# A change to a kernel

A Trainium2 kernel in Tile. Each change is traced through the code before it is run; then its result is given, and at the end why.

## The inputs

From the reference program:

~~~python
D_MODEL = 1024
BATCH = 1
SEQ = 256
DEPTH = 2
N_MIXERS = 2
N_HEADS = 16
HEAD_DIM = D_MODEL // N_HEADS
MOBA_BLOCK = 256
MOBA_TOPK = 3
Q_CHUNK = 32
ROPE_THETA = 10000.0
CONV_WIDTH = 3
D_FF = 2816
RMS_EPS = 1e-6
NEG_INF = -1e30
N_CONV_LAYERS = (DEPTH + 1) // 2
N_ATTN_LAYERS = DEPTH // 2
DEPTH_2 = 1
HEAD_DIM_2 = 64
Q_BLOCK = 128
EPS = 1e-6
NEG = -1e30
FORCE_SCORE = 1e4
SB_HEADS = 8
SB_W = SB_HEADS * HEAD_DIM_2
NSA_HEADS = 8
NSA_GROUPS = 2
NSA_HPG = NSA_HEADS // NSA_GROUPS
NSA_W = NSA_HEADS * HEAD_DIM_2
NSA_KV_W = NSA_GROUPS * HEAD_DIM_2
CMP_LEN = 32
CMP_STRIDE = 16
SEL_BLOCK = 64
SEL_TOPN = 4
WINDOW = 256
HGRN_HEADS = 4
HGRN_DK = 128
HGRN_DV = 128
HGRN_K_W = HGRN_HEADS * HGRN_DK
HGRN_V_W = HGRN_HEADS * HGRN_DV
HGRN_CHUNK = 64
N_BRANCH = 3
IN_SPLITS = (SB_W, SB_W, SB_W, NSA_W, 6 * NSA_KV_W, 3 * NSA_HEADS, HGRN_K_W, HGRN_K_W, HGRN_V_W, HGRN_V_W, N_BRANCH * D_MODEL)
IN_WIDTH = sum(IN_SPLITS)
PEER_HEADS = 8
PEER_NKEYS = 128
PEER_TOPK = 16
def setup_inputs(seed=0):
    out = dict(first_inputs(seed))
    for name, value in second_inputs(seed + 1).items():
        if name != "x":
            out[name + "_2"] = value
    return out
def setup_inputs(seed=0):
    import zlib
    import numpy as np
    out = dict(_drawn_inputs(seed))
    spreads = {}
    factors = {'ffn_norm': 3.174,
     'norm_mix_2': 6.92,
     'norm_ffn_2': 64.0,
     'nsa_cmp_pe_2': 31.928,
     'hgrn_norm_2': 24.224,
     'norm_final_2': 8.1}
    for name, (base, spread) in spreads.items():
        noise = np.random.default_rng([zlib.crc32(name.encode()), seed]).standard_normal(out[name].shape)
        drawn = base * np.exp(spread * noise) if base else spread * noise
        out[name] = jnp.asarray(drawn.astype(out[name].dtype))
    for name, factor in factors.items():
        out[name] = (out[name] * factor).astype(out[name].dtype)
    return out
~~~

## The kernel

This version passes the check below. Parts that the changes do not touch are left out, as marked.

~~~python
from collections import deque
from contextlib import ExitStack
import numpy as np
import concourse.bass as bass
import concourse.tile as tile
from concourse import mybir
from concourse._compat import with_exitstack
F32 = mybir.dt.float32
F32R = mybir.dt.float32r
BF16 = mybir.dt.bfloat16
I32 = mybir.dt.int32
U32 = mybir.dt.uint32
# ... lines 13 to 16 left out
P = 128
T = 256
D = 1024
NK = D // P
# ... lines 21 to 28 left out
def _weights(inp):
# ... lines 30 to 32 left out
    def cols(w, name, order, per=8):
        kpb = 8 // per
# ... lines 35 to 52 left out
    qk = [np.concatenate([64 * (4 * a + h) + 32 * x + half for h in range(4)]) for a in range(4) for x in range(2)]
# ... lines 54 to 63 left out
    hq, hf, hi, hg = (c[2840 + 512 * i:2840 + 512 * (i + 1)] for i in range(4))
# ... lines 65 to 106 left out
def _constants():
# ... lines 108 to 115 left out
    put("ident", np.eye(P))
# ... lines 117 to 124 left out
    put("sb_one", -np.ones((P, P)))
# ... lines 126 to 173 left out
class Stream:
    def __init__(self, nc, w, names, raw, hl, ahead=2):
        self.nc, self.w, self.names, self.raw, self.hl = nc, w, names, raw, hl
# ... lines 177 to 181 left out
            t = self.raw.tile([P, D], F32, name="raw")
# ... lines 183 to 185 left out
    def _split(self, upto):
        nc = self.nc
        while self.n_split < min(upto, len(self.names)):
            b = self.n_split
            self._load(b + RAW)
            raw = self.r.pop(b)
            hi = self.hl.tile([P, D], F32R, name="hi")
            lo = self.hl.tile([P, D], F32R, name="lo")
            nc.scalar.activation(hi, raw, AF.Copy)
# ... lines 195 to 197 left out
    def get(self, name):
# ... lines 199 to 202 left out
        return self.s.pop(b)
class K:
# ... lines 205 to 229 left out
    def bank(self):
        return self.ps.tile([P, 512], F32, name="bank", tag="bank", bufs=8)
    def later(self, fn, cost, key=None):
        self.queue.append((fn, cost, key))
    def pop(self):
        fn, cost, key = self.queue.popleft()
        fn()
        self.done.add(key)
        return cost
    def need(self, key):
        while key not in self.done:
            self.credit -= self.pop()
    def pump(self, credit):
        self.credit = min(self.credit + credit, 2 * credit)
        while self.credit > 0:
            if self.queue:
                self.credit -= self.pop()
            elif self.fill:
                try:
                    self.credit -= next(self.fill[0])
                except StopIteration:
                    self.fill.pop(0)
# ... lines 252 to 256 left out
    def mm3(self, out, wh, wl, xh, xl, start, stop):
        mm = self.nc.tensor.matmul
        mm(out, wh, xh, start=start, stop=False, skip_group_check=True)
        mm(out, wh, xl, start=False, stop=False, skip_group_check=True)
        mm(out, wl, xh, start=False, stop=stop, skip_group_check=True)
    def lin(self, name, nm, nk, xh, xl, kpb=1, hooks=None, need=None, credit=1.45):
        acc = [self.bank() for _ in range((nm + 1) // 2)]
        outs = [acc[m // 2][:, (m % 2) * T:(m % 2 + 1) * T] for m in range(nm)]
        for kb in range(nk // kpb):
            hi, lo = self.W.get(name)
            for j in range(kpb):
                k = kb * kpb + j
                if need:
                    self.need(need(k))
                for m in range(nm):
                    c = slice((j * nm + m) * P, (j * nm + m + 1) * P)
                    self.mm3(outs[m], hi[:, c], lo[:, c], xh(k), xl(k), k == 0 and m % 2 == 0, k == nk - 1)
            if hooks and kb in hooks:
                hooks[kb]()
            self.pump(credit)
        return acc
    def lin_tok(self, name, xh, xl, w=512, nch=2, hooks=None, credit=1.45):
        acc = [[self.bank() for _ in range(nch)] for _ in range(2)]
        for k in range(NK):
            hi, lo = self.W.get(name)
            for tt in range(2):
                ts = slice(tt * P, (tt + 1) * P)
                for ch in range(nch):
                    c = slice(ch * 512, ch * 512 + w)
                    o = acc[tt][ch][:, :w]
                    mm = self.nc.tensor.matmul
                    mm(o, xh(k)[:, ts], hi[:, c], start=k == 0, stop=False, skip_group_check=True)
                    mm(o, xl(k)[:, ts], hi[:, c], start=False, stop=False, skip_group_check=True)
                    mm(o, xh(k)[:, ts], lo[:, c], start=False, stop=k == NK - 1, skip_group_check=True)
            if hooks and k in hooks:
                hooks[k]()
            self.pump(credit)
        return acc
    def split(self, hi, lo, src):
        self.nc.scalar.activation(hi, src, AF.Copy)
        self.nc.vector.tensor_tensor(lo, src, hi.bitcast(F32), ALU.subtract)
    def residual(self, acc, g, hl=True, xh=None, xl=None):
        nc = self.nc
        xh, xl = (self.xh, self.xl) if xh is None else (xh, xl)
        sq = self.sq = self.sqp.tile([P, NK, T], F32, name="sq")
        self.serial += 1
        serial = self.serial
        def one(m):
# ... lines 305 to 307 left out
            if hl:
                nc.scalar.activation(xh[:, m], x, AF.Copy, scale=g[:, m:m + 1])
                nc.vector.scalar_tensor_tensor(xl[:, m], x, g[:, m:m + 1], xh[:, m].bitcast(F32), ALU.mult, ALU.subtract)
            nc.scalar.activation(sq[:, m], x, AF.Square)
        for m in range(NK):
            self.later(lambda m=m: one(m), 0.75, ("x", m, serial))
        return lambda k: ("x", k, serial)
    def rstd(self, sq=None, pool=None, width=D, cols=T, tag="rstd"):
        nc = self.nc
        mm = nc.tensor.matmul
        n = cols // P
        if sq is None:
            self.need(("x", NK - 1, self.serial))
            s = self.small.tile([P, cols], F32, name="ssum")
            nc.vector.tensor_reduce(s, self.sq.rearrange("p m t -> p t m"), AX.X, ALU.add)
            sq = [s]
        b = self.bank()
        for t in range(n):
            for m, s in enumerate(sq):
                mm(b[:, t:t + 1], s[:, t * P:(t + 1) * P], self.ones[:, 0:1], start=t == 0 and m == 0, stop=m == len(sq) - 1, skip_group_check=True)
        v = self.small.tile([P, 8], F32, name="rs_v")[:, :n]
        w = self.small.tile([P, 8], F32, name="rs_w")[:, :n]
        r = (pool or self.small).tile([P, 8], F32, name=tag + "_t")[:, :n]
        nc.scalar.activation(w, b[:, :n], AF.Sqrt, bias=self.eps, scale=1.0 / width)
        nc.vector.tensor_scalar(v, b[:, :n], 1.0 / width, EPS, ALU.mult, ALU.add)
        nc.vector.reciprocal(r, w)
        nc.vector.tensor_tensor(v, v, r, ALU.mult)
        nc.vector.tensor_tensor(v, v, r, ALU.mult)
# ... lines 336 to 350 stand in the diff
        raw = ctx.enter_context(tc.tile_pool(name="raw", bufs=RAW, reuse_waits="tile"))
        hl = ctx.enter_context(tc.tile_pool(name="hl", bufs=3, reuse_waits="tile"))
        self.ps = ctx.enter_context(tc.tile_pool(name="ps", bufs=1, space=PSUM))
        self.pp = pp
        self.x = pp.tile([P, NK, T], F32, name="x")
# ... lines 356 to 363 left out
        self.ident = self.con_load(pp, "ident")
        self.ones = pp.tile([P, P], F32, name="ones")
        nc.gpsimd.memset(self.ones, 1.0)
        self.eps = pp.tile([P, 1], F32, name="eps")
        nc.gpsimd.memset(self.eps, EPS)
        self.xh = pp.tile([P, NK, T], F32R, name="xh")
        self.xl = pp.tile([P, NK, T], F32R, name="xl")
        with ExitStack() as c1:
            self.small = c1.enter_context(tc.tile_pool(name="small", bufs=2, reuse_waits="tile"))
            self.sqp = c1.enter_context(tc.tile_pool(name="sqp", bufs=1, reuse_waits="tile"))
            need = self.residual(None, self.vec("mix0"))
            acc = self.short_conv(need)
            need = self.residual(acc, self.vec("ffn0"))
            acc = self.ffn("fw0", need)
            need = self.residual(acc, self.vec("mix1"))
            acc = self.moba(need)
            need = self.residual(acc, self.vec("ffn1"))
            acc = self.ffn("fw1", need)
            acc = self.hybrid(acc)
        self.peer(acc)
    def short_conv(self, need):
        nc, tc = self.nc, self.tc
        xh, xl = (lambda k: self.xh[:, k]), (lambda k: self.xl[:, k])
        with ExitStack() as c:
            p = c.enter_context(tc.tile_pool(name="sc", bufs=1, reuse_waits="tile"))
            p2 = c.enter_context(tc.tile_pool(name="sc2", bufs=2, reuse_waits="tile"))
            taps = self.taps(p, "scw")
            cv = p.tile([P, NK, T + 2], F32, name="cv")
            nc.vector.memset(cv[:, :, 0:2], 0.0)
            y = p.tile([P, NK, T], F32, name="y")
            yh = p.tile([P, NK, T], F32R, name="yh")
# ... lines 395 to 401 stand in the diff
                cs = p2.tile([P, T], F32, name="cs")
                nc.vector.tensor_tensor(cs, b[:, :T], st["r2"], ALU.mult)
                nc.vector.tensor_tensor(cv[:, j, 2:], b[:, T:], cs, ALU.mult)
                w = [taps[:, t * NK + j:t * NK + j + 1] for t in range(3)]
                nc.scalar.activation(y[:, j], cv[:, j, 2:T + 2], AF.Copy, scale=w[2])
                nc.vector.scalar_tensor_tensor(y[:, j], cv[:, j, 1:T + 1], w[1], y[:, j], ALU.mult, ALU.add)
                nc.vector.scalar_tensor_tensor(y[:, j], cv[:, j, 0:T], w[0], y[:, j], ALU.mult, ALU.add)
            def gate(j, b):
                t = p2.tile([P, T], F32, name="t")
                nc.vector.tensor_tensor(t, b, st["r"], ALU.mult)
# ... lines 412 to 418 stand in the diff
            for j in range(NK):
                self.later(lambda j=j, b=acc[j // 2][:, (j % 2) * T:(j % 2 + 1) * T]: gate(j, b), 1.1, ("y", j))
            return self.lin("sc_out", 8, NK, lambda k: yh[:, k], lambda k: yl[:, k], need=lambda k: ("y", k))
    def ffn(self, fw, need):
        nc, tc = self.nc, self.tc
        xh, xl = (lambda k: self.xh[:, k]), (lambda k: self.xl[:, k])
        with ExitStack() as c:
            p = c.enter_context(tc.tile_pool(name="ff", bufs=1, reuse_waits="tile"))
            p2 = c.enter_context(tc.tile_pool(name="ff2", bufs=3, reuse_waits="tile"))
            NE = 8
            taps = self.taps(p, fw)
            ee = [p.tile([P, 2, T + 2], F32, name=f"e{i}") for i in range(NE)]
            for e in ee:
                nc.gpsimd.memset(e[:, :, 0:2], 0.0)
            ah = p.tile([P, NFF, T], F32R, name="ah")
            al = p.tile([P, NFF, T], F32R, name="al")
# ... lines 435 to 441 stand in the diff
            def conv(j, a):
                e = ee[j % NE]
                if a == 0:
                    ys[j] = p2.tile([P, 2, T], F32, name="y")
                y = ys[j]
                w = [taps[:, o:o + 1] for o in ((t * 2 + a) * NFF + j for t in range(3))]
                nc.scalar.activation(y[:, a], e[:, a, 2:], AF.Copy, scale=w[2])
# ... lines 449 to 452 left out
            def act(j):
                y = ys.pop(j)
                s = p2.tile([P, T], F32, name="s")
                nc.vector.tensor_tensor(s, y[:, 0], y[:, 1], ALU.mult)
# ... lines 457 to 463 stand in the diff
                    j = 4 * g + q
                    for a in range(2):
                        self.later(lambda j=j, a=a: conv(j, a), 0.8)
                    self.later(lambda j=j: act(j), 0.67, (fw, j))
            return self.lin("down", 8, NFF, lambda k: ah[:, k], lambda k: al[:, k], need=lambda k: (fw, k))
    def moba(self, need):
        nc, tc = self.nc, self.tc
        xh, xl = (lambda k: self.xh[:, k]), (lambda k: self.xl[:, k])
        H = 16
        with ExitStack() as c:
            p = c.enter_context(tc.tile_pool(name="mo", bufs=1, reuse_waits="tile"))
            p2 = c.enter_context(tc.tile_pool(name="mo2", bufs=2, reuse_waits="tile"))
# ... lines 476 to 479 left out
            k = p.tile([P, 4, 2, T], F32, name="k")
            v = p.tile([P, 2, D], F32, name="v")
            pt = p.tile([P, H, 384], F32, name="pt")
            oh = p.tile([P, NK, T], F32R, name="oh")
# ... lines 484 to 490 stand in the diff
            def rope(dst, a, b, cs, sn):
                ps = b.rearrange("p (x t) -> p x t", x=2)
                t1 = p2.tile([P, 2, T], F32, name="t1")
                t2 = p2.tile([P, 2, T], F32, name="t2")
                nc.vector.tensor_tensor(t1, ps, st[cs][:, None, :].to_broadcast([P, 2, T]), ALU.mult)
                nc.vector.tensor_tensor(t2, ps, st[sn][:, None, :].to_broadcast([P, 2, T]), ALU.mult)
                nc.vector.tensor_tensor(dst[:, a, 0], t1[:, 0], t2[:, 1], ALU.subtract)
                nc.vector.tensor_tensor(dst[:, a, 1], t1[:, 1], t2[:, 0], ALU.add)
            def scores(h):
                b = self.bank()
# ... lines 501 to 503 left out
                for o, qs, ke in ((b[:, 0:128], slice(0, 128), 128), (b[:, 128:384], slice(128, 256), 256)):
                    for x in range(2):
                        nc.tensor.matmul(o, qa[:, x, qs], ka[:, x, 0:ke], start=first, stop=x == 1, skip_group_check=True,
                                         tile_position=(rs.start, 0))
                        first = False
                return self.softmax_neg(p2, b, causal[:, 128:], causal)
            def transposes(h, pr):
                b = self.bank()
                for i in range(3):
                    nc.tensor.transpose(b[:, i * P:(i + 1) * P], pr[:, i * P:(i + 1) * P], self.ident)
                nc.scalar.activation(pt[:, h], b[:, :384], AF.Copy)
            def heads():
                pr = {}
                for h in range(H + 2):
                    if h < H:
                        self.need(("rope", h // 8))
                        pr[h] = scores(h)
                    if h >= 2:
# ... lines 522 to 528 stand in the diff
                    else:
                        self.later(lambda a=2 * g + i - 2, b=acc[i]: rope(k, a, b, "ck", "sk"), 1.9)
                self.later(lambda: None, 0, ("rope", g))
                if g == 0:
                    self.fill.append(heads())
            acc = self.lin_tok("v", xh, xl)
            for tt in range(2):
                for ch in range(2):
                    nc.scalar.activation(v[:, tt, ch * 512:(ch + 1) * 512], acc[tt][ch], AF.Copy, scale=st["rt"][:, tt:tt + 1])
            self.drain()
            for t in range(NK):
                if t % 2 == 0:
                    b = self.bank()
                o = b[:, (t % 2) * T:(t % 2 + 1) * T]
                for a in range(2):
# ... lines 544 to 546 left out
                    nc.tensor.matmul(oo, v[:, 0, hs], pt[:, h, 0:256], start=t % 2 == 0, stop=False, skip_group_check=True,
                                     tile_position=(0, 64 * a))
                    nc.tensor.matmul(oo[:, 128:], v[:, 1, hs], pt[:, h, 256:384], start=False, stop=True, skip_group_check=True,
# ... lines 550 to 552 left out
            return self.lin("o", 8, NK, lambda k: oh[:, k], lambda k: ol[:, k])
    def softmax_neg(self, pool, b, m0, m1, gate=None):
        nc = self.nc
        t = pool.tile([P, 384], F32, name="sm_t")
        st = pool.tile([P, 4], F32, name="sm_s")
        for i, (cs, m) in enumerate(((slice(0, 128), m0), (slice(128, 384), m1))):
            nc.vector.tensor_tensor_reduce(t[:, cs], b[:, cs], m, 1.0, 3e38, ALU.add, ALU.min, st[:, i:i + 1])
            nc.scalar.activation(t[:, cs], t[:, cs], AF.Exp, bias=st[:, i:i + 1], scale=-1.0, accum_out=st[:, 2 + i:3 + i])
        r = pool.tile([P, 2], F32, name="sm_r")
        nc.vector.reciprocal(r, st[:, 2:4])
# ... lines 563 to 567 left out
    def hybrid(self, acc):
        nc, tc = self.nc, self.tc
        xh, xl = (lambda k: self.xh[:, k]), (lambda k: self.xl[:, k])
        with ExitStack() as c:
            p = c.enter_context(tc.tile_pool(name="hy", bufs=1, reuse_waits="tile"))
            g = p.tile([P, NK], F32, name="g12")
            nc.vector.tensor_tensor(g, self.vec("final1"), self.vec("mix2"), ALU.mult)
# ... lines 575 to 581 stand in the diff
                        x = self.x[:, m]
                        nc.vector.scalar_tensor_tensor(x, x, self.vec("final1", m), st["r1"], ALU.mult, ALU.mult)
# ... lines 584 to 591 stand in the diff
                nc.vector.tensor_scalar(st["r8"], st["r"], 0.125, None, ALU.mult)
                st["rm8"] = p.tile([P, T], F32, name="r12m8")
                nc.vector.tensor_scalar(st["rm8"], st["r"], -0.125, None, ALU.mult)
                st["rt"] = p.tile([P, 2], F32, name="rt12")
                nc.vector.tensor_tensor(st["rt"], rt, st["r1t"], ALU.mult)
            def evac(dst, acc, r):
                self.later(lambda: nc.vector.tensor_tensor(dst, acc.rearrange("p (a t) -> p a t", a=2),
                                                           st[r][:, None, :].to_broadcast([P, 2, T]), ALU.mult), 0.6)
            def evac_tok(dst, acc, w=512):
                for tt in range(2):
                    self.later(lambda tt=tt: nc.scalar.activation(dst[:, tt], acc[tt][:, :w], AF.Copy, scale=st["rt"][:, tt:tt + 1]), 0.5)
            def fill(gen):
# ... lines 604 to 615 stand in the diff
            for i in range(4):
                evac((hf, hq)[i // 2][:, 2 * (i % 2):2 * (i % 2) + 2], acc[i], "r")
            self.later(lambda: self.hgrn_gates(p, hf, hq, hk), 3.0)
            acc = self.lin_tok("sbv_hi", xh, xl)
            sb_v = ps.tile([P, 2, 512], F32, name="sb_v")
# ... lines 621 to 624 left out
            fill(self.stick_breaking(sb_q, sb_k, sb_v, ob["sb"], psb))
            acc = self.lin("nsa", 8, NK, xh, xl)
# ... lines 627 to 629 left out
            evac(ns_q[:, 0:2], acc[0], "rm8")
            evac(ns_q[:, 2:4], acc[1], "rm8")
            evac(ns_k, acc[2], "r")
            evac(ns_c, acc[3], "r")
            hgg = p.tile([P, 4, T], F32, name="hgg")
            ns_v = p.tile([P, 2, 280], F32, name="ns_v")
            ga = [self.bank() for _ in range(2)]
            ta = [self.bank() for _ in range(2)]
            for k in range(NK):
                hi, lo = self.W.get("mix")
                for m in range(4):
                    cs = slice(m * P, (m + 1) * P)
                    self.mm3(ga[m // 2][:, (m % 2) * T:(m % 2 + 1) * T], hi[:, cs], lo[:, cs], xh(k), xl(k), k == 0 and m % 2 == 0, k == NK - 1)
                for tt in range(2):
                    ts = slice(tt * P, (tt + 1) * P)
                    o, cs = ta[tt][:, :280], slice(512, 792)
                    nc.tensor.matmul(o, xh(k)[:, ts], hi[:, cs], start=k == 0, stop=False, skip_group_check=True)
                    nc.tensor.matmul(o, xl(k)[:, ts], hi[:, cs], start=False, stop=False, skip_group_check=True)
                    nc.tensor.matmul(o, xh(k)[:, ts], lo[:, cs], start=False, stop=k == NK - 1, skip_group_check=True)
                self.pump(1.45)
            for i in range(2):
                evac(hgg[:, 2 * i:2 * i + 2], ga[i], "r")
            evac_tok(ns_v, ta, 280)
            gate = p.tile([P, 2, 24], F32, name="gate")
            def gates():
                nc.scalar.activation(gate, ns_v[:, :, 256:280], AF.Sigmoid)
                sg = self.sqp.tile([P, 4, T], F32, name="hsg", tag="sq")
# ... lines 657 to 660 left out
            self.later(gates, 1.5)
# ... lines 662 to 664 left out
            for b in range(3):
                acc = self.lin("merge", 8, NK, xh, xl, credit=2.3)
                for i in range(4):
                    evac(gm[:, 8 * b + 2 * i:8 * b + 2 * i + 2], acc[i], "r")
# ... lines 669 to 673 left out
            def merge(b, i, acc):
# ... lines 675 to 679 left out
                if b == 2:
                    self.split(self.xh[:, 2 * i:2 * i + 2], self.xl[:, 2 * i:2 * i + 2], s)
            order = ("sb", "nsa", "hg")
            def part(b, i):
                o = 4 * (b % 2) + 2 * i
                self.split(self.xh[:, o:o + 2], self.xl[:, o:o + 2], ob[order[b]][:, 2 * i:2 * i + 2])
            for i in range(2):
                self.later(lambda i=i: part(0, i), 0.6, ("part", 0, i))
            for b, n in enumerate(order):
                if b < 2:
                    for i in range(2):
                        self.later(lambda i=i, b=b + 1: part(b, i), 0.6, ("part", b + 1, i))
                o = 4 * (b % 2)
                acc = self.lin("w_" + n, 8, 4, lambda k: self.xh[:, o + k], lambda k: self.xl[:, o + k], need=lambda k: ("part", b, k // 2))
                for i in range(4):
                    self.later(lambda b=b, i=i, a=acc[i]: merge(b, i, a), 1.2 if b else 0.6, ("m", b, i))
            acc = self.lin("w_out", 8, NK, xh, xl, need=lambda k: ("m", 2, k // 2))
# ... lines 697 to 704 left out
                        yield next(g)
                    except StopIteration:
                        gens.remove(g)
    def stick_breaking(self, q, k, v, ov, done):
# ... lines 709 to 715 stand in the diff
            one = self.con_load(p, "sb_one")
            mm = nc.tensor.matmul
            def part1(h):
                rs = slice(64 * (h % 2), 64 * (h % 2) + 64)
                qa, ka = q[rs, h // 2], k[rs, h // 2]
                z = self.bank()
                mm(z[:, 0:256], ka[:, 0:128], qa, start=True, stop=False, skip_group_check=True, tile_position=(rs.start, 0))
                mm(z[:, 256:384], ka[:, 128:256], qa[:, 128:256], start=False, stop=False, skip_group_check=True, tile_position=(rs.start, 0))
                e = p2.tile([P, 384], F32, name="sb_e")
# ... lines 725 to 727 left out
                sp = p2.tile([P, 3, P], F32, name="sb_sp")
# ... lines 729 to 731 left out
            def part2(h, z, sp):
                mm(z[:, 0:256], tri, sp[:, 0:2], start=False, stop=False, skip_group_check=True)
                mm(z[:, 128:256], one, sp[:, 2], start=False, stop=True, skip_group_check=True)
                mm(z[:, 256:384], tri, sp[:, 2], start=False, stop=True, skip_group_check=True)
                a = p2.tile([P, 384], F32, name="sb_a")
                nc.vector.tensor_tensor(a, z[:, :384], madd, ALU.add)
                nc.scalar.activation(a, a, AF.Exp)
                return a
            def part3(h, a):
                if h % 4 == 0:
                    self.sb_o = self.bank()
                o = self.sb_o[64 * (h % 2):64 * (h % 2) + 64, (h // 2 % 2) * T:(h // 2 % 2 + 1) * T]
                hs = slice(64 * h, 64 * h + 64)
                mm(o, v[:, 0, hs], a[:, 0:256], start=h // 2 % 2 == 0, stop=False, skip_group_check=True, tile_position=(0, 64 * (h % 2)))
                mm(o[:, 128:], v[:, 1, hs], a[:, 256:384], start=False, stop=True, skip_group_check=True, tile_position=(0, 64 * (h % 2)))
# ... lines 747 to 760 stand in the diff
        nc, tc = self.nc, self.tc
        mm = nc.tensor.matmul
        if True:
            p = c.enter_context(tc.tile_pool(name="ns", bufs=1, reuse_waits="tile"))
            p2 = c.enter_context(tc.tile_pool(name="ns2", bufs=2, reuse_waits="tile"))
# ... lines 766 to 775 left out
            for i in range(2):
# ... lines 777 to 781 left out
                b = self.bank()
                for l in range(32):
                    for g in range(2):
                        gs = slice(64 * g, 64 * g + 64)
                        mm(b[gs, 0:15], wc[gs, l], xpe[gs, l], start=l == 0, stop=l == 31, skip_group_check=True, tile_position=(64 * g, 64 * g))
# ... lines 787 to 792 left out
            b = self.bank()
            nc.tensor.transpose(b[:, :P], vrep.rearrange("p a c -> p (a c)"), self.ident)
# ... lines 795 to 799 left out
            for g in range(2):
                gs = slice(64 * g, 64 * g + 64)
                b = self.bank()[:, :T]
                for tt in range(2):
                    for i in range(4):
                        o = tt * P + 32 * i
                        mm(b[:, o:o + 32], q[gs, i, tt * P:(tt + 1) * P], kc[gs], start=tt + i == 0, stop=True, skip_group_check=True,
# ... lines 807 to 820 left out
            b = self.bank()
            for g in range(2):
                for tt in range(2):
                    nc.tensor.transpose(b[:, (2 * g + tt) * P:(2 * g + tt + 1) * P], pc[:, tt, g * P:(g + 1) * P], self.ident)
# ... lines 825 to 827 left out
            def load_bias(h):
                t = p2.tile([P, 256], F32, name="alibi")
# ... lines 830 to 832 left out
            def scores(h, br, al):
# ... lines 834 to 836 left out
                b = self.bank()
                mm(b[:, 0:128], qa[:, 0:128], ka[:, 0:128], start=True, stop=True, skip_group_check=True, tile_position=(64 * g, 0))
                mm(b[:, 128:384], qa[:, 128:256], ka, start=False, stop=True, skip_group_check=True, tile_position=(64 * g, 0))
                return self.softmax_neg(p2, b, al[:, 128:], al, gate=gate[:, :, 3 * h + 1 + br])
            def transposes(pr):
                b = self.bank()
                for i in range(3):
                    nc.tensor.transpose(b[:, i * P:(i + 1) * P], pr[:, i * P:(i + 1) * P], self.ident)
                pt = p2.tile([P, 384], F32, name="ptn")
                nc.scalar.activation(pt, b[:, :384], AF.Copy)
                return pt
            def pv(h, br, pt):
                g, i = h // 4, h % 4
                gs = slice(64 * g, 64 * g + 64)
                if br == 0 and g == 0 and i % 2 == 0:
                    self.ns_o = self.bank()
                o = self.ns_o[gs, (i % 2) * T:(i % 2 + 1) * T]
                vs = slice(128 * br + 64 * g, 128 * br + 64 * g + 64)
                mm(o, v[:, 0, vs], pt[:, 0:256], start=br == 0 and i % 2 == 0, stop=False, skip_group_check=True, tile_position=(0, 64 * g))
                mm(o[:, 128:], v[:, 1, vs], pt[:, 256:384], start=False, stop=False, skip_group_check=True, tile_position=(0, 64 * g))
                if br == 1:
                    cs = slice(32 * i, 32 * i + 32)
                    mm(o, vc[cs, gs], pcT[cs, g], start=False, stop=True, skip_group_check=True, tile_position=(32 * i, 64 * g))
                    if g == 1 and i % 2 == 1:
                        nc.vector.tensor_copy(ov[:, i - 1:i + 1], self.ns_o.rearrange("p (a t) -> p a t", a=2))
            s1, s2, al = {}, {}, {}
            for n in range(len(units) + 2):
                if n < len(units):
# ... lines 865 to 867 left out
                    s1[n] = scores(h, br, al[h])
                if 0 <= n - 1 < len(units):
                    s2[n - 1] = transposes(s1.pop(n - 1))
                if n >= 2:
                    pv(*units[n - 2], s2.pop(n - 2))
                yield 0.7
    def hgrn_gates(self, p, hf, hq, hk):
# ... lines 875 to 883 left out
        sg = self.sqp.tile([P, 4, T], F32, name="hsg", tag="sq")
# ... lines 885 to 892 left out
    def hgrn(self, c, q, k, lf, iv, gg, ov):
        nc, tc = self.nc, self.tc
        mm = nc.tensor.matmul
        if True:
            p = c.enter_context(tc.tile_pool(name="hg", bufs=1, reuse_waits="tile"))
# ... lines 898 to 901 left out
            for tt in range(2):
                b = self.bank()
                for h in range(4):
                    nc.tensor.transpose(b[:, h * P:(h + 1) * P], lf[:, h, tt * P:(tt + 1) * P], self.ident)
                self.split(lfh[:, tt], lfl[:, tt], b.rearrange("p (h k) -> p h k", h=4))
            yield 1.2
            osq = self.sqp.tile([P, 4 * T], F32, name="osq", tag="sq")
            x = p.tile([P, 8, 2, P], F32, name="hx")
            at = p.tile([P, 3, P], F32, name="hat")
            def front(h):
                for tt in range(2):
                    for l4 in range(2):
                        b = self.bank()
                        for n, lf in enumerate((lfh, lfl)):
                            if l4 == 0:
                                mm(b[:, 0:128], lf[:, tt, h], lev[:, tt * P:(tt + 1) * P], start=n == 0, stop=n == 1, skip_group_check=True)
                                mm(b[:, 128:512], lf[:, tt, h], lev[:, 256:640], start=False, stop=n == 1, skip_group_check=True)
                            else:
                                mm(b, lf[:, tt, h], lev[:, 640:1152], start=n == 0, stop=n == 1, skip_group_check=True)
# ... lines 921 to 931 left out
            def back(h):
                nc.gpsimd.memset(at, 0.0)
                for l in range(1, 9):
                    if l % 2:
                        b = self.bank().rearrange("p (l a t) -> p l a t", l=2, a=2)
                    for tt in range(2):
# ... lines 938 to 940 left out
                        if l < 8:
                            mm(o, x[:, l, tt], x[:, l, tt], start=first, stop=True, skip_group_check=True)
                        else:
                            mm(o, k[:, h, ts], q[:, h, ts], start=first, stop=True, skip_group_check=True)
# ... lines 945 to 948 left out
                b = self.bank()
                mm(b[:, :P], x[:, 0, 0], x[:, 0, 1], start=True, stop=True, skip_group_check=True)
                nc.vector.tensor_copy(at[:, 1], b[:, :P])
                yield 1.5
                b = self.bank()[:, :T]
                mm(b, iv[:, 0, h * P:(h + 1) * P], at[:, 0:2], start=True, stop=False, skip_group_check=True)
                mm(b[:, 128:], iv[:, 1, h * P:(h + 1) * P], at[:, 2], start=False, stop=True, skip_group_check=True)
                nc.scalar.activation(osq[:, h * T:(h + 1) * T], b, AF.Square)
                nc.vector.tensor_copy(ov[:, h], b)
                yield 0.4
            for h in range(4):
# ... lines 960 to 966 stand in the diff
    def peer(self, acc):
        nc, tc = self.nc, self.tc
        mm = nc.tensor.matmul
        HALF = P // 2
        with ExitStack() as c:
            pk = c.enter_context(tc.tile_pool(name="pk", bufs=1, reuse_waits="tile"))
# ... lines 973 to 979 left out
            hp0 = c.enter_context(tc.tile_pool(name="h0", bufs=1, reuse_waits="tile"))
            H[0] = hp0.tile([P, HALF, T], F32, name="H0")
            def u_phase(half, credit):
                for i in range(HALF):
                    if i % 2 == 0:
                        b = self.bank()
                    hi, lo = self.W.get("u")
                    o = b[:, (i % 2) * T:(i % 2 + 1) * T]
                    for k in range(NK):
                        if half == 0 and i == 0:
                            self.need(("h", k))
                        cs = slice(k * P, (k + 1) * P)
                        self.mm3(o, hi[:, cs], lo[:, cs], self.xh[:, k], self.xl[:, k], k == 0 and i % 2 == 0, k == NK - 1)
# ... lines 993 to 995 left out
            with ExitStack() as c2:
                rp = c2.enter_context(tc.tile_pool(name="rp", bufs=1, reuse_waits="tile"))
                self.small = self.sqp = rp
                qh = rp.tile([P, NK, T], F32R, name="qh")
                ql = rp.tile([P, NK, T], F32R, name="ql")
                qT = rp.tile([P, NK, T], F32, name="qT")
                sk = rp.tile([P, P], F32, name="sk")
                nc.gpsimd.dma_start(sk, self.a["sk"])
                g = self.vec("ffn2")
# ... lines 1005 to 1019 stand in the diff
                        st["r"][:, None, :].to_broadcast([P, 2, T]), ALU.mult), 0.6)
                self.later(lambda: self.fill.append(self.routing(qT, sk, ri, rj, rg)), 0)
                u_phase(0, 1.5)
                self.drain()
            hp1 = c.enter_context(tc.tile_pool(name="h1", bufs=1, reuse_waits="tile"))
            H[1] = hp1.tile([P, HALF, T], F32, name="H1")
            with ExitStack() as c3:
                gp = c3.enter_context(tc.tile_pool(name="gp", bufs=2, reuse_waits="tile"))
# ... lines 1028 to 1031 left out
                acc = [self.bank() for _ in range(4)]
                def parts(i):
                    s = i // 2 % 4 * 2
                    self.split(self.xh[:, s:s + 2], self.xl[:, s:s + 2], H[i // HALF][:, i % HALF:i % HALF + 2])
                parts(0)
                for i in range(P):
# ... lines 1038 to 1043 left out
                    for m in range(NK):
                        cs = slice(m * P, (m + 1) * P)
                        self.mm3(acc[m // 2][:, (m % 2) * T:(m % 2 + 1) * T], hi[:, cs], lo[:, cs], self.xh[:, s], self.xl[:, s],
                                 i == 0 and m % 2 == 0, i == P - 1)
                    self.pump(1.5)
        with ExitStack() as c:
# ... lines 1050 to 1056 stand in the diff
                if m % 2:
                    nc.sync.dma_start(self.out[:, m - 1:m + 1], y[:, m - 1:m + 1])
    def routing(self, qT, sk, ri, rj, rg):
        nc, tc = self.nc, self.tc
        mm = nc.tensor.matmul
        with ExitStack() as c:
            p = c.enter_context(tc.tile_pool(name="ro", bufs=1, reuse_waits="tile"))
            p2 = c.enter_context(tc.tile_pool(name="ro2", bufs=2, reuse_waits="tile"))
# ... lines 1065 to 1072 left out
            for tt in range(2):
                s = p2.tile([P, 8, 2, P], F32, name="ps_s")
                val = p.tile([P, 8, 2, 16], F32, name="val")
                idx = p.tile([P, 8, 2, 16], U32, name="idx")
                for a in range(2):
                    for h4 in range(2):
                        b = self.bank()
                        for h in range(4):
                            mm(b[:, h * P:(h + 1) * P], qT[64 * a:64 * a + 64, 4 * h4 + h, tt * P:(tt + 1) * P], sk[64 * a:64 * a + 64],
                               start=h == 0, stop=True, skip_group_check=True, tile_position=(64 * a, 0))
                        nc.scalar.activation(s[:, 4 * h4:4 * h4 + 4, a], b.rearrange("p (h k) -> p h k", h=4), AF.Copy)
# ... lines 1084 to 1159 left out
                b = self.bank()
                for n, t in enumerate((key[:, 0], key[:, 1], best)):
                    nc.tensor.transpose(b[:, n * P:(n + 1) * P], t.rearrange("p h s -> p (h s)"), self.ident)
# ... lines 1163 to 1172 left out
    def gates(self, pool, H, half, ri, rj, rg, iota):
# ... lines 1174 to 1176 left out
        for t8 in range(T // 8 + 1):
            if t8 < T // 8:
                ts = slice(8 * t8, 8 * t8 + 8)
                oj = pool.tile([P, 2, P, 4], BF16, name="oj")
                oi = pool.tile([P, 2, HALF, 4], BF16, name="oi", bufs=1)
# ... lines 1182 to 1189 left out
            if t8 < T // 8:
                b = self.bank().rearrange("p (t i) -> p t i", t=8)
                for t in range(8):
                    for n in range(3):
                        nc.tensor.matmul(b[:, t], oj[:, t // 4, :, t % 4], gi[:, n, t // 4, :, t % 4], start=t + n == 0, stop=n == 2, skip_group_check=True)
# ... lines 1195 to 1215 left out
~~~

## The check

Each version is built for the chip and then run in the instruction-level simulator with its race detector on. The run must end, and the outputs must be finite and agree with the reference within bounds. A version can fail by a data race, a semaphore race, a deadlock, NaN or inf, wrong values, a read of memory that it has not written, or a refusal by the build. The simulator fills memory that was never written with NaN and refuses most reads of bytes that still belong to an earlier tile. Tile gives a tile its slot at its first write; tiles of one tag take their slots in the order in which the code first writes them, while other ready work may be reordered; a deadlock over slots is found when the kernel is built.

## Change 1, to the kernel above

~~~diff
--- before.py
+++ after.py
@@ -336,15 +336,16 @@
         nc.vector.tensor_scalar(v, v, -0.5, 1.5, ALU.mult, ALU.add)
         nc.vector.tensor_tensor(r, r, v, ALU.mult)
         out = (pool or self.small).tile([P, cols], F32, name=tag)
-        for h in range(0, n, 4):
-            b = self.bank()
-            for t in range(h, min(h + 4, n)):
-                d = self.small.tile([P, P], F32, name="rs_d")
-                nc.vector.tensor_scalar(d, self.ident, r[:, t:t + 1], None, ALU.mult)
-                mm(b[:, (t - h) * P:(t - h + 1) * P], self.ones, d, start=t == h, stop=True, skip_group_check=True)
-            c = min(512, cols - h * P)
-            nc.scalar.activation(out[:, h * P:h * P + c], b[:, :c], AF.Copy)
-        return out, r
+        def spread():
+            for h in range(0, n, 4):
+                b = self.bank()
+                for t in range(h, min(h + 4, n)):
+                    d = self.small.tile([P, P], F32, name="rs_d")
+                    nc.vector.tensor_scalar(d, self.ident, r[:, t:t + 1], None, ALU.mult)
+                    mm(b[:, (t - h) * P:(t - h + 1) * P], self.ones, d, start=t == h, stop=True, skip_group_check=True)
+                c = min(512, cols - h * P)
+                nc.scalar.activation(out[:, h * P:h * P + c], b[:, :c], AF.Copy)
+        return out, r, spread
     def run(self):
         nc, tc, ctx = self.nc, self.tc, self.ctx
         pp = ctx.enter_context(tc.tile_pool(name="pp", bufs=1, reuse_waits="tile"))
@@ -395,7 +396,9 @@
             yl = p.tile([P, NK, T], F32R, name="yl")
             st = {}
             def stats():
-                st["r"], _ = self.rstd()
+                st["r"], _, st["spread"] = self.rstd()
+            def spread():
+                st["spread"]()
                 st["r2"] = self.small.tile([P, T], F32, name="r2")
                 nc.vector.tensor_tensor(st["r2"], st["r"], st["r"], ALU.mult)
             def conv(j, b):
@@ -412,7 +415,7 @@
                 nc.vector.tensor_tensor(y[:, j], t, y[:, j], ALU.mult)
                 self.split(yh[:, j], yl[:, j], y[:, j])
             for g in range(2):
-                acc = self.lin("sc_in", 8, NK, xh, xl, need=need, hooks={NK - 1: stats} if g == 0 else None)
+                acc = self.lin("sc_in", 8, NK, xh, xl, need=need, hooks={4: stats, 7: spread} if g == 0 else None)
                 for q in range(4):
                     self.later(lambda j=4 * g + q, b=acc[q]: conv(j, b), 1.5)
             acc = self.lin("sc_in", 8, NK, xh, xl)
@@ -435,7 +438,7 @@
             st = {}
             ys = {}
             def stats():
-                st["r"], _ = self.rstd()
+                st["r"], _, st["spread"] = self.rstd()
             def evac(j, b):
                 nc.vector.tensor_tensor(ee[j % NE][:, :, 2:], b.rearrange("p (a t) -> p a t", a=2),
                                         st["r"][:, None, :].to_broadcast([P, 2, T]), ALU.mult)
@@ -457,7 +460,7 @@
                 self.split(ah[:, j], al[:, j], s)
             for g in range(6):
                 n = 8 if g < 5 else 4
-                acc = self.lin("up" if n == 8 else "up4", n, NK, xh, xl, kpb=8 // n, need=need, hooks={NK - 1: stats} if g == 0 else None)
+                acc = self.lin("up" if n == 8 else "up4", n, NK, xh, xl, kpb=8 // n, need=need, hooks={4: stats, 7: lambda: st["spread"]()} if g == 0 else None)
                 for q in range(n // 2):
                     self.later(lambda j=4 * g + q, b=acc[q]: evac(j, b), 0.6)
                 for q in range(n // 2):
@@ -484,7 +487,10 @@
             ol = p.tile([P, NK, T], F32R, name="ol")
             st = {}
             def stats():
-                r, st["rt"] = self.rstd(pool=p, tag="mo_r")
+                st["r"], st["rt"], st["spread"] = self.rstd(pool=p, tag="mo_r")
+            def spread():
+                st["spread"]()
+                r = st["r"]
                 for nm, tab, s in (("cq", cos, -0.125), ("sq", sin, -0.125), ("ck", cos, 1.0), ("sk", sin, 1.0)):
                     st[nm] = p.tile([P, T], F32, name=nm)
                     nc.vector.scalar_tensor_tensor(st[nm], tab, s, r, ALU.mult, ALU.mult)
@@ -522,7 +528,7 @@
                         transposes(h - 2, pr.pop(h - 2))
                     yield 0.7
             for g in range(2):
-                acc = self.lin("qk", 8, NK, xh, xl, need=need, hooks={NK - 1: stats} if g == 0 else None)
+                acc = self.lin("qk", 8, NK, xh, xl, need=need, hooks={4: stats, 7: spread} if g == 0 else None)
                 for i in (0, 2, 1, 3):
                     if i < 2:
                         self.later(lambda a=2 * g + i, b=acc[i]: rope(q, a, b, "cq", "sq"), 1.9)
@@ -575,7 +581,9 @@
             need = self.residual(acc, g)
             st = {}
             def stats1():
-                st["r1"], st["r1t"] = self.rstd(tag="r1")
+                st["r1"], st["r1t"], st["spread"] = self.rstd(tag="r1")
+            def spread1():
+                st["spread"]()
                 self.serial += 1
                 for m in range(NK):
                     def one(m=m):
@@ -584,8 +592,11 @@
                         nc.scalar.activation(self.sq[:, m], x, AF.Square)
                     self.later(one, 0.4, ("x", m, self.serial))
             def stats2():
-                r, rt = self.rstd(tag="r2")
+                st["r2"], st["r2t"], st["spread"] = self.rstd(tag="r2")
                 self.dump("xf", self.x)
+            def spread2():
+                st["spread"]()
+                r, rt = st["r2"], st["r2t"]
                 st["r"] = p.tile([P, T], F32, name="r12")
                 nc.vector.tensor_tensor(st["r"], r, st["r1"], ALU.mult)
                 st["r8"] = p.tile([P, T], F32, name="r128")
@@ -604,12 +615,15 @@
                 self.later(lambda: self.fill.append(gen), 0)
             psb = ExitStack()
             ps = psb.enter_context(tc.tile_pool(name="psb", bufs=1, reuse_waits="tile"))
-            acc = self.lin("sbqk", 8, NK, xh, xl, need=need, hooks={2: stats1, 7: stats2})
+            acc = self.lin("sbqk", 8, NK, xh, xl, need=need, hooks={2: stats1, 4: spread1, 7: lambda: self.later(stats2, 0.5)})
             sb_q = ps.tile([P, 4, T], F32, name="sb_q")
             sb_k = ps.tile([P, 4, T], F32, name="sb_k")
-            for i in range(4):
-                evac((sb_q, sb_k)[i // 2][:, 2 * (i % 2):2 * (i % 2) + 2], acc[i], "r8" if i < 2 else "r")
-            acc = self.lin("hfq", 8, NK, xh, xl)
+            sbacc = acc
+            def sb_evac():
+                spread2()
+                for i in range(4):
+                    evac((sb_q, sb_k)[i // 2][:, 2 * (i % 2):2 * (i % 2) + 2], sbacc[i], "r8" if i < 2 else "r")
+            acc = self.lin("hfq", 8, NK, xh, xl, hooks={1: sb_evac})
             hf = p.tile([P, 4, T], F32, name="hf")
             hq = p.tile([P, 4, T], F32, name="hq")
             hk = p.tile([P, 4, T], F32, name="hk")
@@ -709,7 +723,7 @@
         nc, tc = self.nc, self.tc
         with ExitStack() as c:
             p = c.enter_context(tc.tile_pool(name="sb", bufs=1, reuse_waits="tile"))
-            p2 = c.enter_context(tc.tile_pool(name="sb2", bufs=2, reuse_waits="tile"))
+            p2 = c.enter_context(tc.tile_pool(name="sb2", bufs=3, reuse_waits="tile"))
             m01 = self.con_load(p, "sb_m01")
             madd = self.con_load(p, "sb_add")
             tri = self.con_load(p, "sb_tri")
@@ -747,14 +761,15 @@
                 if h % 4 == 3:
                     t = h // 4 * 2
                     nc.vector.tensor_copy(ov[:, t:t + 2], self.sb_o.rearrange("p (a t) -> p a t", a=2))
+            self.tc.keep_in_program_order(nc.scalar.preload_act_table_set("natural_log_exp_and_others"))
             s1, s2 = {}, {}
-            for h in range(10):
+            for h in range(12):
                 if h < 8:
                     s1[h] = part1(h)
-                if 0 <= h - 1 < 8:
-                    s2[h - 1] = part2(h - 1, *s1.pop(h - 1))
                 if 0 <= h - 2 < 8:
-                    part3(h - 2, s2.pop(h - 2))
+                    s2[h - 2] = part2(h - 2, *s1.pop(h - 2))
+                if 0 <= h - 4 < 8:
+                    part3(h - 4, s2.pop(h - 4))
                 yield 0.9
         done.close()
     def nsa(self, c, q, k, xc, v, gate, ov):
@@ -960,7 +975,10 @@
                 yield from front(h)
                 yield from back(h)
             self.dump("o_hg", ov)
-            r, _ = self.rstd([osq], p, P, 4 * T, "hr")
+            r, _, spread = self.rstd([osq], p, P, 4 * T, "hr")
+            yield 0.3
+            yield 0.0
+            spread()
             nc.vector.tensor_tensor(gg, gg, r.rearrange("p (h t) -> p h t", h=4), ALU.mult)
             nc.vector.tensor_tensor(ov, ov, gg, ALU.mult)
             yield 3.0
@@ -1005,15 +1023,17 @@
                 need = self.residual(acc, g, xh=qh, xl=ql)
                 st = {}
                 def stats():
-                    st["r"], _ = self.rstd()
+                    st["r"], _, st["spread"] = self.rstd()
                     self.dump("x2a", self.x)
+                def spread():
+                    st["spread"]()
                     for m in range(NK):
                         def one(m=m):
                             t = self.sq[:, m]
                             nc.vector.scalar_tensor_tensor(t, self.x[:, m], g[:, m:m + 1], st["r"], ALU.mult, ALU.mult)
                             self.split(self.xh[:, m], self.xl[:, m], t)
                         self.later(one, 0.75, ("h", m))
-                acc = self.lin("peer_q", 8, NK, lambda k: qh[:, k], lambda k: ql[:, k], need=need, hooks={3: stats})
+                acc = self.lin("peer_q", 8, NK, lambda k: qh[:, k], lambda k: ql[:, k], need=need, hooks={2: stats, 5: spread})
                 for i in range(4):
                     self.later(lambda i=i, b=acc[i]: nc.vector.tensor_tensor(
                         qT[:, 2 * i:2 * i + 2], b.rearrange("p (a t) -> p a t", a=2),
@@ -1050,7 +1070,8 @@
             self.small = self.sqp = c.enter_context(tc.tile_pool(name="fin", bufs=1, reuse_waits="tile"))
             need = self.residual(acc, None, hl=False)
             need and self.need(need(NK - 1))
-            r, _ = self.rstd([self.sq[:, m] for m in range(NK)])
+            r, _, spread = self.rstd([self.sq[:, m] for m in range(NK)])
+            spread()
             y = self.small.tile([P, NK, T], F32, name="y")
             for m in range(NK):
                 nc.vector.scalar_tensor_tensor(y[:, m], self.x[:, m], self.vec("final2", m), r, ALU.mult, ALU.mult)
~~~

### Trace

1. The diff, hunk by hunk.
- `rstd`: the broadcast part (bank `b`, tiles `rs_d`, write of `out`) moves into a closure `spread`; the return has three items.
- `short_conv`, `ffn`: `stats` at kb 4, `spread` at kb 7; tag `rstd`, pool `small`.
- `moba`: the same; the `cq/sq/ck/sk` tables move into `spread`; pool `mo`.
- `hybrid`: `stats1` at 2, `spread1` at 4, `stats2` queued at 7; `spread2` and the evacuations of `sbqk` move to a hook at kb 1 of the `hfq` product.
- `stick_breaking`: pool `sb2` from 2 to 3 bufs, lags of 2 and 4 instead of 1 and 2, loop of 12, one table preload.
- `hgrn`: two yields before `spread()`.
- `peer`: hooks 2 and 5, and `spread()` at the end.

2. `rstd`. Does `out` have a reader before its write? The tile is made by `out = (pool or self.small).tile(...)` and first written by `nc.scalar.activation(out[:, h * P:h * P + c], b[:, :c], AF.Copy)` inside `spread`. Each reader must therefore come after its call of `spread`. The operands keep their engines and memories: PE writes PSUM, ScalarE copies to SBUF.

3. `short_conv`, first group. `hooks[kb]()` runs after the matmuls of kb 4; `self.need(("x", NK - 1, self.serial))` then pops the rest of the residual, so the four old accumulators have all their readers in the code. Banks: 4 current and 1 for sums. At kb 7 there are 4 current and 1 for the spread. The convs that read `st["r2"]` are queued after `lin` returns, so the write precedes the reads.

4. `ffn`, group 0 has n = 8, kpb = 1, hence kb runs 0 to 7 and both hooks fire. The lambda reads `st["spread"]` when called, after kb 4 set it. `evac` is queued after that product. `moba` has the same shape: `rope` is queued after `lin` has run hook 7, and `st["rt"]` is written at kb 4 by `rstd`. Bank use peaks at 5 plus earlier tiles whose readers are already in the code.

5. `hybrid`, the names first. Can `spread2` find a stale `st["spread"]`, or no `st["r2"]`? `stats2` is queued at kb 7 of `sbqk`, before that kb's `self.pump(credit)`. Take credit 0 at the start: kb 0 pops x0 by need and x1 by pump (-0.05); kb 1 pops x2, x3 (-0.1); at kb 2 `stats1` pops x4 to x7 (-3.1), pump gives -1.65; kb 3 gives -0.2; at kb 4 eight items of 0.4 are queued, pump to 1.25 pops four (-0.35); kb 5 pops three (-0.1); kb 6 pops the last (0.95). At kb 7 the queue holds only `stats2`, and credit is positive, so it is popped there. One more pump, after kb 0 of `hfq`, stands as margin. The names are present when `sb_evac` runs. Lines 252 to 256 are left out.

6. `hybrid`, the banks. All come from `tag="bank", bufs=8`, and PSUM has 8 banks per partition, as the Trainium skill's PSUM page states. The order of first writes in the code is:
- `sbqk`, kb 0: `acc = [self.bank() for _ in range((nm + 1) // 2)]` with nm = 8 gives 4 banks, all written at kb 0 by `for m in range(nm)`.
- sums of r1, spread of r1, sums of r2: one each; each is read by instructions that need no later bank, so each is freed.
- `hfq`, kb 0: 4 more banks, all written at kb 0.
- `hfq`, kb 1, hook `sb_evac`: `spread2()` calls `st["spread"]()`, whose `b = self.bank()` is first written by `mm(b[:, (t - h) * P:...], self.ones, d, ...)`.

7. Which of the 8 can be free when that last bank is wanted? The four `sbqk` banks are read only by `evac(..., sbacc[i], "r8" if i < 2 else "r")`. Those reads multiply by `st["r8"]` and `st["r"]`. Both come from `nc.vector.tensor_tensor(st["r"], r, st["r1"], ALU.mult)` with `r = st["r2"]`, the `out` tile, which is written from the spread bank. So the four `sbqk` banks are released only after the spread bank has been written and read.

8. Could the `hfq` banks help? Their readers are `evac((hf, hq)[i // 2]..., acc[i], "r")`, queued after that product ends. They read the same `st["r"]`, so these four also wait for the spread bank. The total is 4 + 4 = 8 held, and the ninth tile, the spread bank, is what frees any of them.

9. Could reordering let the spread take its slot before the `hfq` accumulators? Tiles of one tag are first written in code order, and all four `hfq` tiles are first written at kb 0, ahead of the hook at kb 1. The spread cannot pass them. The residual's old accumulators are already gone, so nothing else gives up a slot. Before the change, `stats2` ran whole at kb 7 of `sbqk`, with 4 + 1 banks in use, so the broadcast was placed before `hfq` started. The cycle is new and depends on no timing.

10. `stick_breaking`, briefly. At step s, `z` of s, s-1 and s-2 are live, plus `sb_o`, plus 4 of the running product: 8. `sb_sp` has s, s-1, s-2 live, and `sb_a` has s-2, s-3, s-4: 3 each, which matches `bufs=3`. `part2` needs no new bank, so the `z` tiles drain. The range of 12 covers `part3` for h = 7 at step 11. Lines 725 to 731 are left out.

11. `hgrn` reads `r` only after `spread()`; with cols = 1024, n = 8, the spread takes two banks one after the other. In `peer` the queued `one(m)` items come after `st["spread"]()`, and the final `spread()` runs at once.

12. Weighing: no early read, illegal operand or missing name was found. The bank cycle in `hybrid` (8 held by `sbqk` and `hfq`, the ninth needed to release any) is certain on every schedule and should be found when slots are assigned at build. Forecast: a deadlock over PSUM slots.

Verdict before the run: it deadlocks (chance of passing: 4 in 100).

### Result

The version deadlocked.

~~~text
DeadlockException: Deadlock detected!
Tile alibi_9580 (needed by I-9581, InstDMACopy from kernel.py::846) is waiting for a slot of tag 'alibi' (without tag= or offset=, a tile's tag is its name) of pool 'ns2' (bufs=2); all of that tag's slots are held by alibi_9295, alibi_9439.
Tile bank_7782 (needed by I-7785, InstMatmult from kernel.py::345) is waiting for a slot of tag 'bank' (without tag= or offset=, a tile's tag is its name) of pool 'ps' (bufs=8); all of that tag's slots are held by bank_7384, bank_7385, bank_7386, bank_7387, bank_7718, bank_7719, bank_7720, bank_7721.
Tile hi_8032 (needed by I-8034, InstActivation from kernel.py::194) is waiting for a slot of tag 'hi' (without tag= or offset=, a tile's tag is its name) of pool 'hl' (bufs=3); all of that tag's slots are held by hi_7924, hi_7954, hi_7991.
Tile raw_8048 (needed by I-8049, InstDMACopy from kernel.py::183) is waiting for a slot of tag 'raw' (without tag= or offset=, a tile's tag is its name) of pool 'raw' (bufs=4); all of that tag's slots are held by raw_7922, raw_7952, raw_7989, raw_8030.
If the tiles on a line above must be live at the same time, raise bufs= for their tag or give some of them another tag.
  line 1232, in kernel: with tile.TileContext(nc) as tc:
~~~

## Trying a fix

Steps 6 to 9 found it: `bank_7782` at line 345 is the r2 spread; `bank_7384` to `bank_7387` are `sbqk`, `bank_7718` to `bank_7721` `hfq`. The `hi`, `raw` and, likely, `alibi` waits follow. The spread must be written before `hfq`'s banks; other printed spreads precede the next product.

~~~diff
--- before.py
+++ after.py
@@ -616,13 +616,10 @@
             psb = ExitStack()
             ps = psb.enter_context(tc.tile_pool(name="psb", bufs=1, reuse_waits="tile"))
-            acc = self.lin("sbqk", 8, NK, xh, xl, need=need, hooks={2: stats1, 4: spread1, 7: lambda: self.later(stats2, 0.5)})
+            acc = self.lin("sbqk", 8, NK, xh, xl, need=need, hooks={2: stats1, 4: spread1, 6: stats2, 7: spread2})
             sb_q = ps.tile([P, 4, T], F32, name="sb_q")
             sb_k = ps.tile([P, 4, T], F32, name="sb_k")
-            sbacc = acc
-            def sb_evac():
-                spread2()
-                for i in range(4):
-                    evac((sb_q, sb_k)[i // 2][:, 2 * (i % 2):2 * (i % 2) + 2], sbacc[i], "r8" if i < 2 else "r")
-            acc = self.lin("hfq", 8, NK, xh, xl, hooks={1: sb_evac})
+            for i in range(4):
+                evac((sb_q, sb_k)[i // 2][:, 2 * (i % 2):2 * (i % 2) + 2], acc[i], "r8" if i < 2 else "r")
+            acc = self.lin("hfq", 8, NK, xh, xl)
             hf = p.tile([P, 4, T], F32, name="hf")
             hq = p.tile([P, 4, T], F32, name="hq")
~~~

With `stats2` at kb 6 and `spread2` at kb 7 of `sbqk`, four accumulators and one spread bank are live, so the `sbqk` evacuations can release banks for `hfq`. `stats2` finds its squares queued at kb 4, and its `need` pops any still waiting. The split between sums and broadcast stays. The remaining risk is a hidden fault: `stick_breaking` reaches eight banks beside a running product, and `sb2` takes more space. Both counts appear to fit. Chance of passing: 85 in 100.

The patched version passed the check.

The run confirms that the patch cures the fault and that the `sb2` and `stick_breaking` counts pass; it was not run on a chip. It gives up the delay of the second broadcast and the evacuations into `hfq`, leaving one kb between sums and broadcast. "other printed spreads precede the next product" goes too far: in `hgrn`, `spread()` follows two yields of a generator, which can cross into another product. The passing run shows that the check asks for no other mend.

## Why change 1 failed

Tiles of one tag are first written in code order, and a slot is freed by its tile's last reader; so a tile whose result the last readers of all the other slots need must be written before the last free slot goes. The slot rule is the check's, the count of banks the code's. Before the change, `7: stats2` ran the whole of `rstd` inside `sbqk`, with 4 + 1 banks in use.

On a chip. The build stops while the instructions are being ordered, so no program exists and nothing reaches a chip.

On a chip. The build stops while the instructions are being ordered, so no program exists and nothing reaches a chip.

The trace in hindsight. Step 3 has one slip: the first group of `short_conv` has no four old accumulators, since `run` calls `self.residual(None, self.vec("mix0"))` before it; the verdict does not rest on this. Steps 6 to 9 decided it. The credit count of step 5 recounts correctly from the credit of 0 that it assumes (-3.1, -1.65, -0.2, -0.35, -0.1, 0.95), so by that count `stats2` runs at kb 7 and `st["r2"]` exists when `sb_evac` is called. The hooks of `short_conv`, `ffn`, `moba` and `peer`, and the lags in `stick_breaking`, stand unchanged in the patched version, whose pass settles for the simulator the doubts closed in steps 3, 4, 10 and 11. Step 10 calls lines 725 to 731 left out; line 728, the `sb_sp` tile, is printed, and only 725 to 727 and 729 to 731 went unread.

To carry over. When a computation that itself needs a slot is delayed past other first writes of the same tag, count the slots that stay held until its result exists, those of the next product among them where they wait for it too, against the tag's `bufs`, in order of first write.
